# A change to a kernel

A Trainium2 kernel in raw Bass. Each change is traced through the code before it is run; then its result is given, and at the end why.

## The inputs

From the reference program:

~~~python
D_MODEL = 1024
BATCH = 1
SEQ = 256
DEPTH = 2
N_MIXERS = 2
N_SB_LAYERS = (DEPTH + 1) // 2
N_MLA_LAYERS = DEPTH // 2
Q_BLOCK = 128
EPS = 1e-6
SB_HEADS = 16
SB_HEAD_DIM = D_MODEL // SB_HEADS
MLA_HEADS = 16
MLA_Q_LORA = 256
MLA_KV_LORA = 128
MLA_NOPE_DIM = 64
MLA_ROPE_DIM = 32
MLA_V_DIM = 64
ROPE_THETA = 10000.0
D_FF = 2816
FFN_RESIDUAL_WEIGHT = 0.5
N_NORMS_PER_LAYER = 6
N_A_LAYERS = DEPTH // 2
N_B_LAYERS = DEPTH - N_A_LAYERS
M_HEADS = 4
M_DV = D_MODEL // M_HEADS
M_DK = M_DV // 2
M_CHUNK = 64
GATE_CAP = 15.0
M_QK_W = M_HEADS * M_DK
M_V_W = M_HEADS * M_DV
M_IN_COLS = 2 * M_QK_W + 2 * M_V_W + 2 * M_HEADS
M_SPLITS = [M_QK_W, 2 * M_QK_W, 2 * M_QK_W + M_V_W, 2 * M_QK_W + 2 * M_V_W, 2 * M_QK_W + 2 * M_V_W + M_HEADS]
A_HEAD_DIM = 64
A_Q_HEADS = D_MODEL // A_HEAD_DIM
A_KV_HEADS = 4
A_GROUP = A_Q_HEADS // A_KV_HEADS
WINDOW = 128
ROPE_DIM = A_HEAD_DIM // 4
ROPE_THETA_2 = 500000.0
D_FF_2 = 4 * D_MODEL
PLE_DIM = 256
LN_EPS = 1e-5
def setup_inputs(seed=0):
    out = dict(first_inputs(seed))
    for name, value in second_inputs(seed + 1).items():
        if name != "x":
            out[name + "_2"] = value
    return out
def setup_inputs(seed=0):
    import zlib
    import numpy as np
    out = dict(_drawn_inputs(seed))
    spreads = {}
    factors = {'a_b_igate_2': 64.0,
     'a_head_norm_g_2': 36.907,
     'kv_b_2': 8.0,
     'b_b_q_2': 50.167,
     'b_sinks_2': 8.0,
     'b_b_o_2': 4.262,
     'ple_b_gate_2': 8.0}
    for name, (base, spread) in spreads.items():
        noise = np.random.default_rng([zlib.crc32(name.encode()), seed]).standard_normal(out[name].shape)
        drawn = base * np.exp(spread * noise) if base else spread * noise
        out[name] = __import__('jax').numpy.asarray(drawn.astype(out[name].dtype))
    for name, factor in factors.items():
        out[name] = (out[name] * factor).astype(out[name].dtype)
    return out
~~~

## The kernel

This version passes the check below. Parts that the changes do not touch are left out, as marked.

~~~python
from contextlib import ExitStack
import numpy as np
import concourse.bass as bass
from concourse import mybir
F32 = mybir.dt.float32
F32R = mybir.dt.float32r
I32 = mybir.dt.int32
ALU = mybir.AluOpType
ACT = mybir.ActivationFunctionType
AX = mybir.AxisListType
P = 128
S = 256
T = S // P
D = 1024
KD = D // P
BANK = 512
RAW = 2
RING = 4
UNIT = 2048
# ... lines 20 to 23 left out
MG = FF2 // GW
EPS = 1e-6
LN_EPS = 1e-5
HEADS = 16
HD = 64
PAIRS = HEADS // 2
QB = 3 * P
NG = 12 * KD + 3
# ... lines 32 to 36 left out
M_HEADS = 4
# ... lines 38 to 42 left out
MASKED = -1e30
# ... lines 44 to 48 left out
STAGES = ["ffn", "sb", "ffn", "ffn", "mla", "ffn", "mlstm", "mlp", "ple", "swa", "mlp", "ple"]
class Chain:
    def __init__(self, eng, sem):
        self.eng, self.sem, self.n = eng, sem, 0
    def link(self, ins):
        self.n += 1
        ins.then_inc(self.sem, 1)
        self.eng.wait_ge(self.sem, self.n)
# ... lines 57 to 61 left out
def build(nc, a, out):
    ctx = ExitStack()
    with ctx:
        def sb(name, shape, dt=F32):
            return ctx.enter_context(nc.sbuf_tensor(name, shape, dt))
        def sem(name):
            return ctx.enter_context(nc.semaphore(name))
        x = sb("x_rows", [P, T, D])
        xn = sb("scratch_rows", [P, T, D])
        xT = sb("turned_halves", [P, 2, KD, S], F32R)
        xTh, xTl = xT[:, 0], xT[:, 1]
        raw = sb("weights_raw", [P, RAW, UNIT])
        whi = sb("weights_high", [P, RING, UNIT], F32R)
        wlo = sb("weights_low", [P, RING, UNIT], F32R)
# ... lines 76 to 78 left out
        vec = sb("row_vectors", [P, 3, D])
        gain_rows = sb("gain_rows", [NG, P])
        gain_cols = sb("gain_columns", [P, NG])
        ident = sb("identity", [P, P])
# ... lines 83 to 93 stand in the diff
        pos_rows = sb("positions_rows", [4, P])
        pos = sb("positions", [P, 4])
# ... lines 96 to 101 left out
        sinks = sb("sinks", [P, HEADS])
        minus_sinks = sb("minus_sinks", [P, HEADS])
        gate_bias = sb("gate_bias", [P, 2 * M_HEADS])
        acc = ctx.enter_context(nc.psum_tensor("acc", [P, T, D], F32))
# ... lines 106 to 111 stand in the diff
        result = sem("result_ready")
        x_ready = sem("x_ready")
        gains_loaded = sem("gains_loaded")
        gains_turned = sem("gains_turned")
        gains_kept = sem("gains_kept")
        vec_loaded = [sem(f"vec_loaded_{s}") for s in range(3)]
        ident_ready = sem("ident_ready")
# ... lines 119 to 122 left out
        scales_ready = sem("rms_scales_ready")
# ... lines 124 to 127 left out
        turned = sem("turned")
# ... lines 129 to 137 left out
        dve_chain = sem("dve_chain")
        pool_chain = sem("pool_chain")
        pool_order = sem("pool_order")
        out_stored = sem("out_stored")
        pos_loaded = sem("positions_loaded")
        pos_made = sem("positions_float")
        pos_turned = sem("positions_turned")
        angles_ready = sem("angles_ready")
        trig_ready = sem("trig_ready")
        masks_ready = sem("masks_ready")
        freq_ready = sem("frequencies_ready")
        bias_ready = sem("bias_masks_ready")
        sinks_loaded = sem("sinks_loaded")
# ... lines 151 to 157 stand in the diff
        def col_units(w):
            return w.rearrange("(k p) (g n) -> g p k n", p=P, n=GW)
# ... lines 160 to 163 left out
        ffn_in = [[col_units(a["ffn_w_in"][l, f]) for f in range(2)] for l in range(2)]
# ... lines 165 to 173 left out
        VECTORS = [(v, s, j) for s, name in enumerate(STAGES)
# ... lines 175 to 179 left out
        TOTAL = at
        def slot(tensor, u, k):
            return tensor[:, u % tensor.shape[1], :].rearrange("p (k n) -> p k n", k=k)
        NARROW = {}
        for name, U, _ in plan:
# ... lines 185 to 206 left out
        sb_a = work[:, 6144:6144 + 4 * QB].rearrange("p (b n) -> p b n", b=4)
        sb_e = work[:, 7680:7680 + 4 * QB].rearrange("p (b n) -> p b n", b=4)
# ... lines 209 to 246 left out
        NMAX, SUMS, RECIP, SINKX, SMALL = range(5)
        ATT = ("rows_kept_v", "roped", "roped_v", "k_copied", "fill_ready", "fill_a", "fill_v", "v_kept", "scores_ready",
               "max_ready", "probs_ready", "probs_turned", "probs_kept", "out_ready", "sum_read", "sink_exp",
               "squares", "c_rows", "c_turned", "c_high", "c_kept")
# ... lines 251 to 257 stand in the diff
            if j < 6:
                return hTh[:, j // 2, j % 2, r], hTl[:, j // 2, j % 2, r]
# ... lines 260 to 262 left out
        def rope(E, order, rows, sin, cos, n, at, tiles=range(T)):
            heads = rows.shape[2]
# ... lines 265 to 269 left out
            for t in tiles:
                c = cos[:, t, :].unsqueeze(1).broadcast_to([P, heads, n])
                s_ = sin[:, t, :].unsqueeze(1).broadcast_to([P, heads, n])
                for dst, src, by in ((0, x1, c), (1, x2, s_), (2, x2, c), (3, x1, s_)):
                    last = E.tensor_tensor(prods[dst][:, t], src[:, t], by, ALU.mult)
# ... lines 275 to 277 left out
            for t in tiles:
                last = E.tensor_tensor(x1[:, t], prods[0][:, t], prods[1][:, t], ALU.subtract)
                order.count(last)
                last = E.tensor_tensor(x2[:, t], prods[2][:, t], prods[3][:, t], ALU.add)
# ... lines 282 to 287 left out
        def diagonal(ap):
            return ap.rearrange("p (b n) -> p b n", n=P)[:, 0:3:2, :]
# ... lines 290 to 295 stand in the diff
            def ffn(U, l, f):
                w_in, w_out = ffn_in[l][f], ffn_out[l][f]
                for r in range(FG):
                    gate, up, down = ffn_units(U, r)
# ... lines 300 to 320 left out
                        load(U + 2 * h + c, w[h, c], 4, BANK)
            def columns(U, w, col, n):
# ... lines 323 to 337 stand in the diff
                if name == "sb":
                    w_in, w_out = a["sb_w_in"][0], a["sb_w_out"][0]
                    quarters(U, w_in, 2 * D)
                    qk = col_units(w_in[:, 0:2 * D])
# ... lines 342 to 367 left out
                if name == "ple":
                    if s > 1:
                        sp.wait_ge(x_ready, T * (s - 1))
                    sp.dma_start(ple_rows, a["p_2"][n].rearrange("b (t p) n -> p (b t) n", p=P)).then_inc(p_loaded, 16)
                    quarters(U, a["ple_w_gate_2"][n])
# ... lines 373 to 397 stand in the diff
                    ins = nc.gpsimd.memset(inv_freq[:, col + j:col + j + 1], float(f))
                    ins.then_inc(freq_ready, 1)
            for bias in (causal, window):
                nc.gpsimd.memset(bias[:, :], 0.0).then_inc(pool_chain, 1)
            pool.wait_ge(pool_chain, 6)
            for bias in (causal, window):
                d = diagonal(bias[:, :])
                nc.gpsimd.affine_select(out=d, in_=d, compare_op=ALU.is_ge, fill=MASKED, base=0,
# ... lines 406 to 411 stand in the diff
            pool.dma_start(sinks[:, :], a["b_sinks_2"][0].partition_broadcast(P)).then_inc(sinks_loaded, 16)
            def mla_stage():
                pool.wait_ge(trig_ready, 1)
                pool.wait_ge(mla_s["c_kept"], 8)
                pool.dma_start(mla_kT[NOPE:MLA_W, 1:HEADS, :],
                               mla_kT[NOPE:MLA_W, 0:1, :].broadcast_to([ROPE, HEADS - 1, S])).then_inc(mla_s["k_copied"], 16)
# ... lines 418 to 420 left out
            def mlstm_stage(s, nv):
                if s:
                    pool.wait_ge(x_ready, T * s)
# ... lines 424 to 436 left out
            def swa_stage():
# ... lines 438 to 443 left out
                rope(nc.gpsimd, order, swa_q[:, :, 8:HEADS, 0:ROPE2], sin2, cos2, ROPE2 // 2, 8192).then_inc(swa_s["roped"], 1)
            def vectors(upto):
                while sent[0] < min(upto, len(VECTORS)):
                    n = sent[0]
                    if n >= 3:
                        _, s, j = VECTORS[n - 3]
                        if STAGES[s] == "swa" and j < 2:
                            pool.wait_ge(swa_s["rows_kept_v"], (1, 3)[j])
                        else:
                            pool.wait_ge(x_ready, T * (s + 1))
# ... lines 454 to 472 stand in the diff
                    mlstm_stage(s, used)
                if name == "swa":
# ... lines 475 to 478 left out
        def _(pe):
            def wait_unit(u):
                pe.wait_ge(unit_ready, u + 1)
# ... lines 482 to 526 left out
            def joined_half(u, h, bank):
# ... lines 528 to 530 left out
                for k in range(KD):
                    nc.tensor.matmul(both.rearrange("p (c s) -> p c s", c=2), wh[:, k, c], xT[:, :, k, :], start=k == 0, stop=False,
                                     skip_group_check=True)
                for k in range(KD):
                    mm = nc.tensor.matmul(both[:, 0:S], wl[:, k, c], xTh[:, k, :], start=False, stop=k == KD - 1,
                                          skip_group_check=True)
# ... lines 537 to 540 left out
                joined_half(u, 1, bank).then_inc(unit_done, 1)
            def group_rows(u, t, col):
# ... lines 543 to 548 stand in the diff
                return mm
            def open_rows(u, part, turn_second):
                for t in range(T):
                    if t:
# ... lines 553 to 559 stand in the diff
            def turn_hidden(dst, rows):
                for k in range(2):
                    for t in range(T):
                        mm = nc.tensor.transpose(dst[:, k * S + t * P:k * S + (t + 1) * P], rows(k, t), ident[:, :])
# ... lines 564 to 689 left out
            def sb_stage(U, turn_second):
# ... lines 691 to 703 left out
                def out_tile(u, c, k0, t):
                    wait_unit(u)
                    wh, wl = slot(whi, u, 4), slot(wlo, u, 4)
                    for k in range(4):
                        mm = product(acc[:, t, c * BANK:(c + 1) * BANK], sb_out(k0 + k, slice(t * P, (t + 1) * P)),
                                     (wh[:, k, :], wl[:, k, :]), k0 + k == 0, k0 + k == KD - 1)
                    return mm
                def scores(p):
# ... lines 712 to 732 stand in the diff
                        pe.wait_ge(sbs["out_kept"], p - 1)
                    heads = [(acc[HD * e:HD * e + HD, p % 2, :], sb_a[:, (2 * p + e) % 4, :], (2 * p + e) * HD) for e in range(2)]
                    for o, w, at in heads:
                        nc.tensor.matmul(o[:, 0:S], sb_v[:, 0, at:at + HD], w[:, 0:S], start=True, stop=False,
                                         skip_group_check=True)
                    for o, w, at in heads:
                        nc.tensor.matmul(o[:, P:S], sb_v[:, 1, at:at + HD], w[:, S:QB], start=False, stop=True,
                                         skip_group_check=True).then_inc(sbs["out_ready"], 1)
                halves = iter([(n, half) for n in range(8) for half in range(2)])
                def groups(count):
                    for _ in range(count):
                        group(*next(halves))
# ... lines 745 to 751 stand in the diff
                    if p == 5:
# ... lines 753 to 759 left out
                    if p == 6:
                        pe.wait_ge(sbs["out_kept"], PAIRS // 2)
# ... lines 762 to 819 left out
                    nc.tensor.matmul(acc[:, 1, c], p[:, S:QB], v(h, 1), start=False, stop=True).then_inc(sm["out_ready"], 1)
# ... lines 821 to 1007 left out
            def ple_stage(U, n, turn_second):
# ... lines 1009 to 1011 left out
                wh, wl = slot(whi, u, 2), slot(wlo, u, 2)
                for t in range(T):
# ... lines 1014 to 1038 stand in the diff
                        turn(m + 1, x, lambda t: (x_ready, T * (s + 1) - 1 + t), 0)
                if name == "ple":
                    pe.wait_ge(ple_s["kept"], n + 1)
# ... lines 1042 to 1064 left out
        def _(act):
            chain = Chain(act, act_chain)
            A = nc.scalar.activation
            next_unit, sums, first_sums = [0], [0], [0]
            def split(u):
                act.wait_ge(landed[u % RAW], 16 * (u // RAW + 1))
                if u >= RING:
                    act.wait_ge(unit_done, u - RING + 1)
                A(part(whi, u), part(raw, u), ACT.Copy).then_inc(high_ready, 1)
            def split_to(u):
                while next_unit[0] < min(u, TOTAL):
                    split(next_unit[0])
                    next_unit[0] += 1
            def root_mean_square(src, t, at, half=False):
                sums[0] += 1
                A(xn[:, t, :], src, ACT.Square, accum_out=stat[:, at:at + 1]).then_inc(squared, 1)
# ... lines 1081 to 1089 stand in the diff
                          ACT.Copy).then_inc(turned_high, 1)
                    else:
                        for k in (2 * b, 2 * b + 1):
                            ins = A(xTh[:, k, r], wk[:, b, t * S + (k % 2) * P:t * S + (k % 2 + 1) * P], ACT.Copy,
                                    scale=gain[:, k:k + 1])
                        ins.then_inc(turned_high, 1)
            def keep_mixed(name, o, pairs):
                for b in pairs:
                    act.wait_ge(mix_turned, KD // 2 * o + b + 1)
# ... lines 1099 to 1112 stand in the diff
                root_mean_square(acc[:, 0, :], 0, 0, half)
                if scaled:
                    act.wait_ge(x_ready, T * s - 1)
# ... lines 1116 to 1123 left out
                if scaled:
                    act.wait_ge(x_ready, T * s)
                    root_mean_square(x[:, 1, :], 1, 5)
                keep_turned(m, gain, 1)
            def leave_norm(norms, U, m):
                act.preload_act_table_set("sqrt_and_others")
                for t in range(T):
# ... lines 1131 to 1133 left out
                    if t == 0:
                        keep_turned(m, None, 0)
                        split_to(U + 3)
# ... lines 1137 to 1146 stand in the diff
                    keep_turned(m, None, 1)
            def hidden_step(h, back, bank, source, buffer, func, unit, splits, sums):
# ... lines 1149 to 1153 left out
                if sums:
                    act.wait_ge(summed, sums)
                    A(hid[:, buffer, :], source, func).then_inc(act_ready, 1)
                else:
                    A(hid[:, buffer, :], wk[:, bank, :], func).then_inc(act_ready, 1)
# ... lines 1159 to 1190 left out
            def mlp(U, H, F, n):
# ... lines 1192 to 1200 left out
                A(hTh[:, 1].rearrange("p k s -> p (k s)"), wk[:, 0, :], ACT.Copy).then_inc(ple_s["high"], 1)
            def sb_stage(U):
                def keep_k(j):
                    act.wait_ge(unit_done, U + 6 + 2 * j)
                    A(sb_k[:, 2 * j:2 * j + 2, :].rearrange("p j s -> p (j s)"), sb_rows(2 * j + 1),
                      ACT.Copy).then_inc(sbs["k_kept"], 1)
                def logs(h):
                    act.wait_ge(sbs["abs_ready"], h + 1)
                    e = sb_e[:, h % 4, :]
                    chain.link(A(e, e, ACT.Exp, scale=-1.0))
                    A(e, e, ACT.Ln, bias=1.0).then_inc(sbs["log_ready"], 1)
                def weights(h):
# ... lines 1213 to 1219 stand in the diff
                split_to(U + 8)
                for p in range(PAIRS + 3):
                    if p < PAIRS:
                        logs(2 * p)
                        logs(2 * p + 1)
                    if 1 <= p <= PAIRS:
                        weights(2 * p - 2)
                        weights(2 * p - 1)
                    if p in (1, 3, 5):
                        keep_k((p + 1) // 2)
                    split_to(U + 9 + min(p, 7))
                    if p >= 2 and p - 2 < PAIRS:
                        pair_high(p - 2)
                split_to(U + 18)
# ... lines 1234 to 1300 left out
            def mlstm_stage(U, o):
# ... lines 1302 to 1326 left out
                for h in range(M_HEADS):
                    act.wait_ge(ml["bounded"], h + 1)
                    A(ml_decay[:, h, :], ml_decay[:, h, :], ACT.Exp).then_inc(ml["decay_ready"], 1)
# ... lines 1330 to 1335 left out
            def swa_stage(U, o):
                split_to(U + 7)
                keep_fills(swa_s, range(0, 2), 0, swa_kT, HD, 2)
                keep_fills(swa_s, range(2, 6), 0, swa_qT, HD, 2)
                split_to(U + 8)
# ... lines 1341 to 1346 stand in the diff
            for s, (name, U, n) in enumerate(plan + [(None, TOTAL, 0)]):
                scaled = name in ("ffn", "sb", "mla")
                gain = None
                if scaled:
                    col = {"ffn": (6 * (n // 2) + 4 * (n % 2)), "sb": 2, "mla": 8}[name] * KD
                    gain = gain_cols[:, col:col + KD]
                if before is None:
                    enter_first(m, gain)
                if before in ("ffn", "sb", "mla"):
                    if s == 1:
                        act.wait_ge(angles_ready, 1)
                        A(trig[:, :], angle[:, :], ACT.Sin).then_inc(trig_ready, 1)
# ... lines 1359 to 1387 left out
        def _(dve):
            chain = Chain(dve, dve_chain)
            V = nc.vector
            next_unit = [0]
            def split(u):
                dve.wait_ge(high_ready, u + 1)
                V.tensor_tensor(part(wlo, u), part(raw, u), part(whi, u).bitcast(F32), ALU.subtract).then_inc(unit_ready, 1)
            def split_to(u):
# ... lines 1396 to 1404 stand in the diff
                                        xTh[:, 2 * b:2 * b + 2, r].bitcast(F32), ALU.subtract).then_inc(turned_kept, 1)
                    else:
                        for k in (2 * b, 2 * b + 1):
                            ins = V.scalar_tensor_tensor(xTl[:, k, r], wk[:, b, t * S + (k % 2) * P:t * S + (k % 2 + 1) * P],
                                                         gain[:, k:k + 1], xTh[:, k, r].bitcast(F32),
                                                         ALU.mult, ALU.subtract)
                        ins.then_inc(turned_kept, 1)
            def keep_mixed(name, o, pairs):
                for b in pairs:
                    dve.wait_ge(mix_high, KD // 2 * o + b + 1)
                    V.tensor_tensor(xTl[:, 2 * b:2 * b + 2, :].rearrange("p k s -> p (k s)"), mix_bank(name, b),
                                    xTh[:, 2 * b:2 * b + 2, :].rearrange("p k s -> p (k s)").bitcast(F32),
                                    ALU.subtract).then_inc(mix_kept, 1)
# ... lines 1418 to 1421 left out
            def scale_rows(t):
                wait_std()
                y = stat[:, 32 + t:33 + t]
                chain.link(V.reciprocal(y, stat[:, 6 + t:7 + t]))
                V.tensor_scalar(scales[:, t, :], ident[:, :], y, None, ALU.mult).then_inc(scales_ready, 1)
            def wait_result(s, U, t):
                if t == 0:
                    dve.wait_ge(result, s)
# ... lines 1430 to 1441 stand in the diff
                    wait_result(s, U, t)
                    dve.wait_ge(squared, stds[0] + 1)
                    chain.count(V.tensor_tensor(xn[:, t, :], acc[:, t, :], vec[:, nv % 3, :], ALU.mult))
                def add(t):
                    V.scalar_tensor_tensor(x[:, t, :], xn[:, t, :], stat[:, 8 + t:9 + t], x[:, t, :],
                                           ALU.mult, ALU.add).then_inc(x_ready, 1)
# ... lines 1448 to 1516 left out
            def mlp(U, H, n):
# ... lines 1518 to 1532 left out
                V.tensor_tensor(hTl[:, 1].rearrange("p k s -> p (k s)"), wk[:, 0, :],
                                hTh[:, 1].rearrange("p k s -> p (k s)").bitcast(F32), ALU.subtract).then_inc(ple_s["kept"], 1)
            def sb_stage(U):
                def keep_q(j):
                    dve.wait_ge(unit_done, U + 5 + 2 * j)
                    V.tensor_scalar(sb_q[:, 2 * j:2 * j + 2, :].rearrange("p j s -> p (j s)"), sb_rows(2 * j),
                                    HD ** -0.5, None, ALU.mult).then_inc(sbs["q_kept"], 1)
                def absolute(h):
                    dve.wait_ge(sbs["z_ready"], h + 1)
                    if h >= 4:
                        dve.wait_ge(sbs["logits_ready"], h - 3)
                    V.tensor_scalar(sb_e[:, h % 4, :].bitcast(I32), wk[:, h % 4, 0:QB].bitcast(I32), 0x7fffffff, None,
                                    ALU.bitwise_and).then_inc(sbs["abs_ready"], 1)
                def softplus(h):
# ... lines 1547 to 1558 stand in the diff
                    ins = V.tensor_copy(sb_v[:, t, :], acc[:, t, :])
# ... lines 1560 to 1566 stand in the diff
                        absolute(2 * p)
                        absolute(2 * p + 1)
                        softplus(2 * p)
                        softplus(2 * p + 1)
                    if p in (0, 2, 4):
                        keep_q(p // 2 + 1)
                    split_to(U + 9 + min(p, 7))
                    if p >= 2 and p - 2 < PAIRS:
                        pair_low(p - 2)
                split_to(U + 18)
# ... lines 1577 to 1837 left out
            def leave_ple(s, U, n, nv, m):
                dve.wait_ge(vec_loaded[nv % 3], 16 * (nv // 3 + 1))
                for t in range(T):
                    if t == 0:
                        dve.wait_ge(result, s)
                    else:
# ... lines 1844 to 1850 stand in the diff
                        dve.wait_ge(ple_s["projected"], n + 1)
# ... lines 1852 to 1854 left out
                    return V.tensor_tensor(xn[:, t, :], xn[:, t, :], by, ALU.mult)
                def add(t):
# ... lines 1857 to 1865 stand in the diff
                    keep_turned(m, None, 1)
                    split_to(U + 3)
# ... lines 1868 to 1875 stand in the diff
                for col, t, f, n in ((0, 0, 0, 16), (16, 1, 0, 16), (32, 2, 16, 8), (40, 3, 16, 8)):
                    chain.link(V.tensor_scalar(angle[:, col:col + n], inv_freq[:, f:f + n], pos[:, t:t + 1], None, ALU.mult))
                chain.link(V.tensor_copy(angle[:, 48:96], angle[:, 0:48]))
                chain.link(V.tensor_scalar(turns[:, 0:48], angle[:, 0:48], INV_TURN, None, ALU.mult))
                chain.link(V.tensor_scalar(turns[:, 48:96], angle[:, 48:96], INV_TURN, 0.25, ALU.mult, ALU.add))
                chain.link(V.tensor_copy(turns_i[:, :], turns[:, :]))
                chain.link(V.tensor_copy(turns[:, :], turns_i[:, :]))
                for part in TURN_PARTS:
# ... lines 1884 to 1892 stand in the diff
                scaled = name in ("ffn", "sb", "mla")
                gain = None
                if scaled:
                    col = {"ffn": (6 * (n // 2) + 4 * (n % 2)), "sb": 2, "mla": 8}[name] * KD
                    gain = gain_cols[:, col:col + KD]
# ... lines 1898 to 1921 left out
                    mlstm_stage(U, outs)
# ... lines 1923 to 1929 stand in the diff
                    if name == "swa":
# ... lines 1931 to 1945 left out
~~~

## The check

Each version is built for the chip and then run in the instruction-level simulator with its race detector on. The run must end, and the outputs must be finite and agree with the reference within bounds. A version can fail by a data race, a semaphore race, a deadlock, NaN or inf, wrong values, a read of memory that it has not written, or a refusal by the build. The simulator fills memory that was never written with NaN and refuses most reads of bytes that still belong to an earlier tile.

## Change 1, to the kernel above

~~~diff
--- before.py
+++ after.py
@@ -83,11 +83,14 @@
         scales = sb("rms_scales", [P, T, P])
         eps = sb("eps", [P, 3])
         stat = sb("stat", [P, 64])
+        with nc.sbuf_tensor("work_front", [P, 9216], F32), nc.sbuf_tensor("softplus_halves", [P, 2, 4, QB], F32R) as halves, \
+                nc.sbuf_tensor("exact_masks", [P, 4, P], F32R) as sb_masks:
+            sb_high, sb_low = halves[:, 0], halves[:, 1]
         work = sb("work", [P, 13312])
         probs_T = sb("probs_turned", [P, 2, QB])
         neg_tri = sb("minus_lower", [P, P])
         neg_ones = sb("minus_ones", [P, P])
-        later = sb("later_mask", [P, P])
+        later = sb("later_bias", [P, P])
         causal = sb("causal_bias", [P, QB])
         window = sb("window_bias", [P, QB])
         pos_i = sb("positions_int", [4, P], I32)
@@ -106,6 +109,9 @@
         wk = ctx.enter_context(nc.psum_tensor("wk", [P, 4, BANK], F32))
         landed = [sem(f"unit_landed_{s}") for s in range(RAW)]
         high_ready = sem("unit_high_ready")
+        first_landed = sem("first_half_landed")
+        first_high = sem("first_half_high")
+        first_low = sem("first_half_low")
         unit_ready = sem("unit_ready")
         unit_done = sem("unit_done")
         x_loaded = [sem(f"x_loaded_{t}") for t in range(T)]
@@ -151,7 +157,7 @@
         mixed = sem("mixed")
         sbs = {n: sem("sb_" + n) for n in (
             "v_kept", "q_kept", "k_kept", "z_ready", "abs_ready", "log_ready", "softplus_ready", "logits_ready",
-            "raw_ready", "weights_ready", "out_ready", "out_high", "out_kept")}
+            "weights_ready", "masks_kept", "out_ready", "out_high", "out_kept")}
         block = ctx.enter_context(nc.Block())
         x_d = a["x"].rearrange("b (t p) d -> p (b t) d", p=P)
         out_d = out.rearrange("b (t p) d -> p (b t) d", p=P)
@@ -251,7 +257,8 @@
         mla_s = {n: sem("mla_" + n) for n in ATT + ("in_ready", "q_rows", "v_first")}
         swa_s = {n: sem("swa_" + n) for n in ATT}
         p_loaded = sem("ple_rows_loaded")
-        ple_s = {n: sem("ple_" + n) for n in ("turned", "high", "kept", "biased", "gate", "projected", "times")}
+        ple_s = {n: sem("ple_" + n) for n in ("turned", "high", "kept", "biased", "gate", "projected", "half_projected", "times")}
+        half_ready = sem("last_half_ready")
         whole = work[:, 12288:12800]
         ple_rows = work[:, 12800:13312].rearrange("p (t n) -> p t n", t=T)
         def sb_out(j, r=slice(0, S)):
@@ -290,6 +297,8 @@
         @block.sync
         def _(sp):
             def load(u, src, k, n):
+                if u == 0:
+                    return
                 if u >= RAW:
                     sp.wait_ge(unit_ready, u - RAW + 1)
                 sp.dma_start(slot(raw, u, k)[:, :, 0:n], src).then_inc(landed[u % RAW], 16)
@@ -323,15 +332,11 @@
                 w = col_units(w[:, col:col + n * GW])
                 for j in range(n):
                     load(U + j, w[j], 8, GW)
-            for t in range(T):
-                sp.dma_start(x[:, t, :], x_d[:, t, :]).then_inc(x_loaded[t], 16)
-            sp.dma_start(gain_rows[0:12 * KD, :], g.rearrange("l n (k p) -> (l n k) p", p=P)).then_inc(gains_loaded, 16)
-            sp.dma_start(gain_rows[12 * KD:12 * KD + 2, :],
-                         a["mla_q_norm"].rearrange("l (k p) -> (l k) p", p=P)).then_inc(gains_loaded, 16)
-            sp.dma_start(gain_rows[12 * KD + 2:NG, :], a["mla_kv_norm"]).then_inc(gains_loaded, 16)
-            for t in range(2):
-                sp.dma_start(pos_i[2 * t:2 * t + 2, :], a[("positions", "positions_2")[t]].rearrange(
-                    "b (t p) -> (b t) p", p=P)).then_inc(pos_loaded, 16)
+            first = slot(raw, 0, 8)
+            sp.dma_start(x[:, 0, :], x_d[:, 0, :]).then_inc(x_loaded[0], 16)
+            sp.dma_start(first[:, 0:4, :], ffn_in[0][0][0][:, 0:4, :]).then_inc(first_landed, 16)
+            sp.dma_start(first[:, 4:8, :], ffn_in[0][0][0][:, 4:8, :]).then_inc(landed[0], 16)
+            sp.dma_start(x[:, 1, :], x_d[:, 1, :]).then_inc(x_loaded[1], 16)
             for s, (name, U, n) in enumerate(plan):
                 if name == "ffn":
                     ffn(U, n // 2, n % 2)
@@ -373,25 +378,32 @@
                     load(U + 4, row_units(a["ple_w_proj_2"][n])[0], 2, D)
                 if name == "mlp":
                     mlp(U, n)
-            for t in range(T):
-                sp.wait_ge(x_ready, T * (len(STAGES) - 1) + t + 1)
-                sp.dma_start(out_d[:, t, :], x[:, t, :]).then_inc(out_stored, 16)
-            sp.wait_ge(out_stored, 16 * T)
+            last = T * (len(STAGES) - 1)
+            sp.wait_ge(x_ready, last + 1)
+            sp.dma_start(out_d[:, 0, :], x[:, 0, :]).then_inc(out_stored, 16)
+            sp.wait_ge(half_ready, 1)
+            sp.dma_start(out_d[:, 1, 0:BANK], x[:, 1, 0:BANK]).then_inc(out_stored, 16)
+            sp.wait_ge(x_ready, last + 2)
+            sp.dma_start(out_d[:, 1, BANK:D], x[:, 1, BANK:D]).then_inc(out_stored, 16)
+            sp.wait_ge(out_stored, 48)
         @block.gpsimd
         def _(pool):
             for j, value in enumerate((EPS, 4 * EPS, LN_EPS)):
                 nc.gpsimd.memset(eps[:, j:j + 1], value).then_inc(eps_ready, 1)
+            for t in range(2):
+                pool.dma_start(pos_i[2 * t:2 * t + 2, :], a[("positions", "positions_2")[t]].rearrange(
+                    "b (t p) -> (b t) p", p=P)).then_inc(pos_loaded, 16)
             nc.gpsimd.memset(ident[:, :], 0.0).then_inc(pool_chain, 1)
             pool.wait_ge(pool_chain, 1)
             nc.gpsimd.affine_select(out=ident[:, :], in_=ident[:, :], compare_op=ALU.not_equal, fill=1.0,
                                     base=0, pattern=[[-1, P]], channel_multiplier=1).then_inc(ident_ready, 1)
             nc.gpsimd.memset(neg_tri[:, :], -1.0).then_inc(pool_chain, 1)
             nc.gpsimd.memset(neg_ones[:, :], -1.0).then_inc(pool_chain, 1)
-            nc.gpsimd.memset(later[:, :], 1.0).then_inc(pool_chain, 1)
+            nc.gpsimd.memset(later[:, :], 0.0).then_inc(pool_chain, 1)
             pool.wait_ge(pool_chain, 4)
             nc.gpsimd.affine_select(out=neg_tri[:, :], in_=neg_tri[:, :], compare_op=ALU.is_ge, fill=0.0,
                                     base=0, pattern=[[-1, P]], channel_multiplier=1).then_inc(masks_ready, 1)
-            nc.gpsimd.affine_select(out=later[:, :], in_=later[:, :], compare_op=ALU.is_gt, fill=0.0,
+            nc.gpsimd.affine_select(out=later[:, :], in_=later[:, :], compare_op=ALU.is_gt, fill=MASKED,
                                     base=0, pattern=[[1, P]], channel_multiplier=-1).then_inc(masks_ready, 1)
             for col, theta, width in ((0, 10000.0, ROPE), (16, 500000.0, ROPE2)):
                 for j, f in enumerate(inverse_frequencies(theta, width)):
@@ -406,6 +418,7 @@
                                         pattern=[[0, 2], [-1, P]], channel_multiplier=1).then_inc(bias_ready, 1)
             nc.gpsimd.affine_select(out=window[:, P:S], in_=window[:, P:S], compare_op=ALU.is_gt, fill=MASKED, base=0,
                                     pattern=[[1, P]], channel_multiplier=-1).then_inc(bias_ready, 1)
+            pool.wait_ge(unit_ready, RING)
             for j, b in enumerate(("a_b_igate_2", "a_b_fgate_2")):
                 pool.dma_start(gate_bias[:, j * M_HEADS:(j + 1) * M_HEADS],
                                a[b][0].partition_broadcast(P)).then_inc(ml["bias_loaded"], 16)
@@ -454,19 +467,10 @@
                     v = VECTORS[n][0]
                     pool.dma_start(vec[:, n % 3, 0:v.shape[0]], v.partition_broadcast(P)).then_inc(vec_loaded[n % 3], 16)
                     sent[0] += 1
-            def sb_stage():
-                for h in range(HEADS):
-                    pool.wait_ge(sbs["raw_ready"], h + 1)
-                    d = diagonal(sb_a[:, h % 4, :])
-                    nc.gpsimd.affine_select(out=d, in_=d, compare_op=ALU.is_gt, fill=0.0, base=0,
-                                            pattern=[[0, 2], [1, P]], channel_multiplier=-1,
-                                            ).then_inc(sbs["weights_ready"], 1)
             order = Chain(pool, pool_order)
             sent, used = [0], 0
             for s, (name, U, n) in enumerate(plan):
                 vectors(used + 3)
-                if name == "sb":
-                    sb_stage()
                 if name == "mla":
                     mla_stage()
                 if name == "mlstm":
@@ -543,6 +547,8 @@
                 wh, wl = slot(whi, u, 8), slot(wlo, u, 8)
                 r = slice(t * P, (t + 1) * P)
                 for k in range(KD):
+                    if u == 0 and t == 0 and k == 4:
+                        wait_unit(0)
                     wait_turned(k, t)
                     mm = product(acc[:, t, col:col + GW], (xTh[:, k, r], xTl[:, k, r]),
                                  (wh[:, k, :], wl[:, k, :]), k == 0, k == KD - 1)
@@ -553,7 +559,10 @@
                         turn_second()
                     for j in range(2):
                         if t == 0:
-                            wait_unit(u + j)
+                            if u + j:
+                                wait_unit(u + j)
+                            else:
+                                pe.wait_ge(first_low, 1)
                         mm = part(j, t)
                         if t:
                             mm.then_inc(unit_done, 1)
@@ -712,21 +721,27 @@
                     pe.wait_ge(sbs["q_kept"], p // 2 + 1)
                     pe.wait_ge(sbs["k_kept"], p // 2 + 1)
                     if p >= 2:
-                        pe.wait_ge(sbs["raw_ready"], 2 * p - 2)
+                        pe.wait_ge(sbs["weights_ready"], 2 * p - 2)
                     heads = [(wk[:, (2 * p + e) % 4, :], sb_q[HD * e:HD * e + HD, p, :], sb_k[HD * e:HD * e + HD, p, :])
                              for e in range(2)]
                     for z, q, k in heads:
                         nc.tensor.matmul(z[:, 0:S], k[:, 0:P], q, start=True, stop=False, skip_group_check=True)
                     for z, q, k in heads:
-                        nc.tensor.matmul(z[:, S:QB], k[:, P:S], q[:, P:S], start=False, stop=False,
+                        nc.tensor.matmul(z[:, S:QB], k[:, P:S], q[:, P:S], start=False, stop=False, skip_group_check=True)
+                    for z, q, k in heads:
+                        nc.tensor.matmul(diagonal(z[:, 0:QB]), sb_masks[:, 2, :],
+                                         sb_masks[:, 3, :].unsqueeze(1).broadcast_to([P, 2, P]), start=False, stop=False,
                                          skip_group_check=True).then_inc(sbs["z_ready"], 1)
                 def tails(h):
                     pe.wait_ge(sbs["softplus_ready"], h + 1)
-                    z, sp = wk[:, h % 4, :], sb_e[:, h % 4, :]
-                    nc.tensor.matmul(z[:, 0:S], neg_tri[:, :], sp[:, 0:S], start=False, stop=False, skip_group_check=True)
-                    nc.tensor.matmul(z[:, P:S], neg_ones[:, :], sp[:, S:QB], start=False, stop=False, skip_group_check=True)
-                    nc.tensor.matmul(z[:, S:QB], neg_tri[:, :], sp[:, S:QB], start=False, stop=True,
-                                     skip_group_check=True).then_inc(sbs["logits_ready"], 1)
+                    z = wk[:, h % 4, :]
+                    for half in (sb_high, sb_low):
+                        sp = half[:, h % 4, :]
+                        nc.tensor.matmul(z[:, P:S], sb_masks[:, 1, :], sp[:, S:QB], start=False, stop=False,
+                                         skip_group_check=True)
+                        mm = nc.tensor.matmul(z[:, 0:QB], sb_masks[:, 0, :], sp, start=False, stop=half is sb_low,
+                                              skip_group_check=True)
+                    mm.then_inc(sbs["logits_ready"], 1)
                 def values(p):
                     pe.wait_ge(sbs["weights_ready"], 2 * p + 2)
                     if p >= 2:
@@ -745,7 +760,7 @@
                 groups(4)
                 pe.wait_ge(sbs["v_kept"], 1)
                 groups(1)
-                pe.wait_ge(masks_ready, 2)
+                pe.wait_ge(sbs["masks_kept"], 1)
                 behind = {0: 2, 1: 2, 2: 1, 3: 2, 4: 3}
                 for p in range(PAIRS):
                     scores(p)
@@ -1014,25 +1029,29 @@
                     r = slice(t * P, (t + 1) * P)
                     if t:
                         pe.wait_ge(ple_s["biased"], T * n + 1)
-                    for k in range(2):
-                        for c in range(2):
+                    for c in range(2):
+                        for k in range(2):
                             q = slice(c * BANK, (c + 1) * BANK)
                             dst = acc[:, 0, q] if t else wk[:, c, :]
                             mm = product(dst, (hTh[:, 1, k, r], hTl[:, 1, k, r]),
                                          (wh[:, k, q], wl[:, k, q]), k == 0, k == 1)
+                        if t and c == 0:
+                            mm.then_inc(ple_s["half_projected"], 1)
                     mm.then_inc(unit_done if t else ple_s["projected"], 1)
             pe.wait_ge(ident_ready, 1)
+            for _ in range(7):
+                nc.tensor.matmul(acc[:, 0, 0:P], ident[:, :], ident[:, :], start=True, stop=True)
             pe.wait_ge(gains_loaded, 48)
-            nc.tensor.transpose(wk[:, 3, 0:NG], gain_rows[:, :], ident[0:NG, 0:NG]).then_inc(gains_turned, 1)
-            pe.wait_ge(pos_made, 1)
-            nc.tensor.transpose(wk[:, 2, 0:4], pos_rows[:, :], ident[0:4, 0:4]).then_inc(pos_turned, 1)
-            pe.wait_ge(gains_kept, 2)
+            nc.tensor.transpose(acc[:, 1, BANK:BANK + NG], gain_rows[:, :], ident[0:NG, 0:NG]).then_inc(gains_turned, 1)
             m = rows = hidden = outs = 0
             for s, (name, U, n) in enumerate(plan):
                 scaled = name in ("ffn", "sb", "mla")
                 def turn_rows(t, m=m, s=s, rows=rows, scaled=scaled):
                     turn(m, x, lambda t: (scales_ready, T * rows + t + 1) if scaled else (x_ready, T * s - 1 + t), t, scaled)
-                def turn_second(turn_rows=turn_rows):
+                def turn_second(turn_rows=turn_rows, s=s):
+                    if s == 0:
+                        pe.wait_ge(pos_made, 1)
+                        nc.tensor.transpose(acc[:, 1, BANK:BANK + 4], pos_rows[:, :], ident[0:4, 0:4]).then_inc(pos_turned, 1)
                     turn_rows(1)
                 def between(s=s, m=m):
                     if plan[s + 1][0] == "mlstm":
@@ -1081,9 +1100,9 @@
                 act.wait_ge(squared, sums[0])
                 A(stat[:, at + 2:at + 3], stat[:, at:at + 1], ACT.Sqrt, scale=(4.0 if half else 1.0) / D,
                   bias=eps[:, 1:2] if half else eps[:, 0:1]).then_inc(std_ready, 1)
-            def keep_turned(m, gain, t):
+            def keep_turned(m, gain, t, pairs=range(KD // 2)):
                 r = slice(t * P, (t + 1) * P)
-                for b in range(KD // 2):
+                for b in pairs:
                     act.wait_ge(turned, KD * m + 4 * t + b + 1)
                     if gain is None:
                         A(xTh[:, 2 * b:2 * b + 2, r], wk[:, b, t * S:(t + 1) * S].rearrange("p (k s) -> p k s", k=2),
@@ -1099,14 +1118,21 @@
                     A(xTh[:, 2 * b:2 * b + 2, :].rearrange("p k s -> p (k s)"), mix_bank(name, b),
                       ACT.Copy).then_inc(mix_high, 1)
             def enter_first(m, gain):
-                for t in range(T):
-                    act.wait_ge(x_loaded[t], 16)
-                    root_mean_square(x[:, t, :], t, 4 + t)
+                act.wait_ge(x_loaded[0], 16)
+                root_mean_square(x[:, 0, :], 0, 4)
+                act.wait_ge(first_landed, 16)
+                A(slot(whi, 0, 8)[:, 0:4, :], slot(raw, 0, 8)[:, 0:4, :], ACT.Copy).then_inc(first_high, 1)
                 act.wait_ge(gains_kept, 1)
-                for t in range(T):
-                    split_to(t + 1)
-                    keep_turned(m, gain, t)
-                    split_to(t + 2)
+                keep_turned(m, gain, 0, range(2))
+                act.wait_ge(landed[0], 16)
+                A(slot(whi, 0, 8)[:, 4:8, :], slot(raw, 0, 8)[:, 4:8, :], ACT.Copy).then_inc(high_ready, 1)
+                next_unit[0] = 1
+                keep_turned(m, gain, 0, range(2, KD // 2))
+                split_to(2)
+                act.wait_ge(x_loaded[1], 16)
+                root_mean_square(x[:, 1, :], 1, 5)
+                keep_turned(m, gain, 1)
+                split_to(3)
             def leave_rms(s, half, U, m, gain, scaled):
                 act.preload_act_table_set("sqrt_and_others")
                 act.wait_ge(result, s)
@@ -1137,10 +1163,11 @@
                 keep_turned(m, None, 1)
             def leave_ple(n, U, m):
                 act.preload_act_table_set("sigmoid_and_others")
-                split_to(U + 2)
                 for t in range(T):
                     act.wait_ge(ple_s["biased"], T * n + t + 1)
                     A(xn[:, t, :], xn[:, t, :], ACT.Sigmoid).then_inc(ple_s["gate"], 1)
+                    if t == 0:
+                        split_to(U + 2)
                 if U < TOTAL:
                     keep_turned(m, None, 0)
                     split_to(U + 3)
@@ -1213,7 +1240,7 @@
                     act.wait_ge(sbs["logits_ready"], h + 1)
                     if h >= 4:
                         act.wait_ge(sbs["out_ready"], h - 3)
-                    A(sb_a[:, h % 4, :], wk[:, h % 4, 0:QB], ACT.Exp).then_inc(sbs["raw_ready"], 1)
+                    A(sb_a[:, h % 4, :], wk[:, h % 4, 0:QB], ACT.Exp).then_inc(sbs["weights_ready"], 1)
                 split_to(U + 7)
                 keep_k(0)
                 act.preload_act_table_set("natural_log_exp_and_others")
@@ -1341,6 +1368,10 @@
                 attention("swa", o, swa_s, True)
                 split_to(U + 10)
             m = hidden = norms = opened = outs = 0
+            act.dma_start(gain_rows[0:12 * KD, :], g.rearrange("l n (k p) -> (l n k) p", p=P)).then_inc(gains_loaded, 16)
+            act.dma_start(gain_rows[12 * KD:12 * KD + 2, :],
+                          a["mla_q_norm"].rearrange("l (k p) -> (l k) p", p=P)).then_inc(gains_loaded, 16)
+            act.dma_start(gain_rows[12 * KD + 2:NG, :], a["mla_kv_norm"]).then_inc(gains_loaded, 16)
             act.preload_act_table_set("sqrt_and_others")
             act.wait_ge(eps_ready, 3)
             before = None
@@ -1396,9 +1427,9 @@
                 while next_unit[0] < min(u, TOTAL):
                     split(next_unit[0])
                     next_unit[0] += 1
-            def keep_turned(m, gain, t):
+            def keep_turned(m, gain, t, pairs=range(KD // 2)):
                 r = slice(t * P, (t + 1) * P)
-                for b in range(KD // 2):
+                for b in pairs:
                     dve.wait_ge(turned_high, KD * m + 4 * t + b + 1)
                     if gain is None:
                         V.tensor_tensor(xTl[:, 2 * b:2 * b + 2, r], wk[:, b, t * S:(t + 1) * S].rearrange("p (k s) -> p k s", k=2),
@@ -1430,12 +1461,26 @@
                 else:
                     dve.wait_ge(unit_done, U)
             def enter_first(m, gain):
-                for t in range(T):
-                    scale_rows(t)
-                for t in range(T):
-                    split_to(t + 1)
-                    keep_turned(m, gain, t)
-                    split_to(t + 2)
+                def first_half(c, after, done):
+                    k = slice(4 * c, 4 * c + 4)
+                    dve.wait_ge(after, 1)
+                    V.tensor_tensor(slot(wlo, 0, 8)[:, k, :], slot(raw, 0, 8)[:, k, :], slot(whi, 0, 8)[:, k, :].bitcast(F32),
+                                    ALU.subtract).then_inc(done, 1)
+                dve.wait_ge(ident_ready, 1)
+                scale_rows(0)
+                gains()
+                first_half(0, first_high, first_low)
+                dve.wait_ge(gains_kept, 1)
+                keep_turned(m, gain, 0, range(2))
+                positions()
+                first_half(1, high_ready, unit_ready)
+                next_unit[0] = 1
+                keep_turned(m, gain, 0, range(2, KD // 2))
+                split_to(2)
+                scale_rows(1)
+                keep_turned(m, gain, 1)
+                positions_turned()
+                split_to(3)
             def leave_rms(s, U, nv, m, gain, scaled, ahead):
                 dve.wait_ge(vec_loaded[nv % 3], 16 * (nv // 3 + 1))
                 def weighted(t):
@@ -1547,12 +1592,17 @@
                     dve.wait_ge(sbs["log_ready"], h + 1)
                     e = sb_e[:, h % 4, :]
                     chain.link(V.scalar_tensor_tensor(e, wk[:, h % 4, 0:QB], 0.0, e, ALU.max, ALU.add))
-                    V.tensor_tensor(diagonal(e), diagonal(e), later[:, :].unsqueeze(1).broadcast_to([P, 2, P]),
-                                    ALU.mult).then_inc(sbs["softplus_ready"], 1)
+                    high = sb_high[:, h % 4, :]
+                    chain.link(V.tensor_copy(high, e))
+                    V.tensor_tensor(sb_low[:, h % 4, :], e, high.bitcast(F32), ALU.subtract).then_inc(sbs["softplus_ready"], 1)
                 def pair_low(j):
                     dve.wait_ge(sbs["out_high"], j + 1)
                     V.tensor_tensor(sb_out(j)[1], acc[:, j % 2, 0:S], sb_out(j)[0].bitcast(F32),
                                     ALU.subtract).then_inc(sbs["out_kept"], 1)
+                dve.wait_ge(masks_ready, 2)
+                for m, mask in enumerate((neg_tri, neg_ones, ident, later)):
+                    ins = V.tensor_copy(sb_masks[:, m, :], mask[:, :])
+                ins.then_inc(sbs["masks_kept"], 1)
                 split_to(U + 6)
                 dve.wait_ge(unit_done, U + 4)
                 for t in range(T):
@@ -1560,7 +1610,6 @@
                 ins.then_inc(sbs["v_kept"], 1)
                 split_to(U + 7)
                 keep_q(0)
-                dve.wait_ge(masks_ready, 2)
                 split_to(U + 8)
                 for p in range(PAIRS + 3):
                     if p < PAIRS:
@@ -1844,7 +1893,7 @@
                         dve.wait_ge(unit_done, U - 1)
                     V.tensor_tensor(xn[:, t, :], acc[:, t, :], vec[:, nv % 3, :], ALU.add).then_inc(ple_s["biased"], 1)
                     if t == 0:
-                        split_to(U + 2)
+                        split_to(U + 1)
                 def times(t):
                     dve.wait_ge(ple_s["gate"], T * n + t + 1)
                     if t == 0:
@@ -1857,9 +1906,21 @@
                     V.tensor_tensor(x[:, t, :], x[:, t, :], xn[:, t, :], ALU.add).then_inc(x_ready, 1)
                 chain.link(times(0))
                 add(0)
+                if U == TOTAL:
+                    dve.wait_ge(ple_s["gate"], T * n + 2)
+                    for c, done in enumerate((half_ready, x_ready)):
+                        q = slice(c * BANK, (c + 1) * BANK)
+                        if c:
+                            dve.wait_ge(unit_done, U)
+                        else:
+                            dve.wait_ge(ple_s["half_projected"], n + 1)
+                        chain.link(V.tensor_tensor(xn[:, 1, q], xn[:, 1, q], acc[:, 0, q], ALU.mult))
+                        V.tensor_tensor(x[:, 1, q], x[:, 1, q], xn[:, 1, q], ALU.add).then_inc(done, 1)
+                    return
                 times(1).then_inc(ple_s["times"], 1)
                 if U < TOTAL:
                     keep_turned(m, None, 0)
+                    split_to(U + 2)
                 dve.wait_ge(ple_s["times"], n + 1)
                 add(1)
                 if U < TOTAL:
@@ -1868,8 +1929,9 @@
             def positions():
                 dve.wait_ge(pos_loaded, 32)
                 V.tensor_copy(pos_rows[:, :], pos_i[:, :]).then_inc(pos_made, 1)
+            def positions_turned():
                 dve.wait_ge(pos_turned, 1)
-                V.tensor_copy(pos[:, :], wk[:, 2, 0:4]).then_inc(gains_kept, 1)
+                V.tensor_copy(pos[:, :], acc[:, 1, BANK:BANK + 4]).then_inc(gains_kept, 1)
             def angles():
                 dve.wait_ge(gains_kept, 2)
                 dve.wait_ge(freq_ready, 24)
@@ -1884,9 +1946,9 @@
                     chain.link(V.scalar_tensor_tensor(angle[:, :], turns[:, :], -part, angle[:, :], ALU.mult, ALU.add))
                 chain.link(V.tensor_scalar(angle[:, 48:96], angle[:, 48:96], float(np.pi / 2), None, ALU.add))
                 V.tensor_scalar(angle[:, :], angle[:, :], SIN_MAX, -SIN_MAX, ALU.min, ALU.max).then_inc(angles_ready, 1)
-            dve.wait_ge(gains_turned, 1)
-            V.tensor_copy(gain_cols[:, :], wk[:, 3, 0:NG]).then_inc(gains_kept, 1)
-            positions()
+            def gains():
+                dve.wait_ge(gains_turned, 1)
+                V.tensor_copy(gain_cols[:, :], acc[:, 1, BANK:BANK + NG]).then_inc(gains_kept, 1)
             m = hidden = norms = nv = outs = 0
             before = None
             for s, (name, U, n) in enumerate(plan + [(None, TOTAL, 0)]):
@@ -1923,7 +1985,7 @@
                 if name == "swa":
                     swa_stage(U, outs, nv)
                 if name == "ple":
-                    split_to(U + 6)
+                    split_to(U + 5)
                 if name in ("mla", "mlstm", "swa"):
                     keep_mixed(name, outs, range(2, KD // 2))
                     outs += 1
~~~

### Trace

1. Hunks in order.
- `work_front`, `halves` and `sb_masks` are allocated and released before `work`; `later` is renamed.
- New semaphores: `first_landed`, `first_high`, `first_low`, `masks_kept`, `half_projected`, `half_ready`; `raw_ready` goes.
- SP: unit 0 loads in two halves, gain and position loads leave this queue, and the output is stored in three DMAs.
- Pool: position DMAs, `later` as 0/-1e30, a wait on `unit_ready` 4, and `sb_stage` removed.
- PE: half-unit waits, mask matmuls in `scores`, split tails, `c` outermost in the ple projection, seven warm-up matmuls, gain and position transposes into `acc` bank 3.
- ACT: `enter_first` reordered, `pairs`, splits moved in `leave_ple`, Exp increments `weights_ready`, gain DMAs.
- DVE: `first_half`, `softplus` split, `masks_kept` copies, splits moved, last-stage halves, `gains`, `positions_turned`.

2. Overlay bytes. `work_front` covers columns 0..9215, `halves` is 2*4*384 = 3072 columns (9216..12287), and `sb_masks` is 512 (12288..12799). If the released space is handed to `work` next, all lie inside its 13312 columns. `sb_a` is 6144..7679 and `sb_e` is 7680..9215, so neither is touched. `sb_masks` shares columns with `whole`, but `ple_rows` begins at 12800. The other views of `work` are left out; q, k and v of 2048 columns each would fill 0..6143. Nothing printed that is live in sb collides.

3. Unit 0. SP sends `first[:, 0:4]` to `first_landed` and `first[:, 4:8]` to `landed[0]`, each +16. Unit 2 brings `landed[0]` to 32, the value `split(2)` awaits. Can unit 2 overwrite raw slot 0 early? Its load waits `unit_ready` 1, which only `first_half(1, high_ready, unit_ready)` gives. That follows DVE's first subtract and both ACT copies. The slot is protected.

4. PE on unit 0: it waits `first_low` 1, runs k = 0..3, and at k = 4 executes `wait_unit(0)`. `first_low` follows `first_high`, so both whi and wlo of k 0..3 are written. The t = 1 pass relies on the earlier waits of the same queue.

5. Start-up liveness. DVE: `scale_rows(0)` needs ACT's Sqrt; then `gains()` needs `gains_turned`. PE gives that after `gains_loaded` 48, from three ACT DMAs issued before ACT waits on anything of the stage. PE then turns x row 0 on `scales_ready` 1. ACT waits `gains_kept` 1, keeps pairs 0,1, copies the second half, and keeps pairs 2,3. DVE keeps the same order, with `positions()` and the second subtract in between. ACT `split_to(2)` precedes the second root mean square, and DVE `split_to(2)` precedes `scale_rows(1)`. PE's `turn_second` needs `pos_made` (DVE, already passed) and `scales_ready` 2. No cycle appears. Stat columns are 4,6 and then 5,7, matching `6 + t`.

6. Bank 3 of `acc`. The position transpose overwrites columns that `gains()` reads. It waits `pos_made`, which DVE increments behind the gain copy, so that read is over. A harder question: `positions_turned()` reads `acc[:, 1, BANK:BANK + 4]` after `keep_turned(m, gain, 1)`, and PE no longer waits `gains_kept` 2. Rows t = 1 write `acc[:, 1, col:col+GW]` once the halves are kept. If col stays below 512 for j = 0,1, this is bank 2 and there is neither overlap nor bank conflict. If one part used bank 3, it would be unordered. The ffn `part` is left out. With GW = 256 (2048 columns over k = 8), two parts fit one bank exactly. Later bank 3 writers need hidden data that DVE keeps behind this read in its queue. This place stays the least certain.

7. The warm-ups write `acc[:, 0, 0:P]`, which nobody reads before `start=k == 0` overwrites it. Their operand `ident` is behind `ident_ready`.

8. Pool's `wait_ge(unit_ready, RING)` blocks later DMAs, `vectors` included. Reaching 4 takes splits of units 0..3, raw slots freed at `unit_ready` 1 and 2, and no `unit_done`, since u < RING. Row vectors first matter in leaving stage 0. Masks, frequencies and biases precede the wait.

9. Mask matmul. lhsT is the identity, rhs is `later` repeated twice, and the output is blocks 0 and 2 of 384 columns, both diagonal. Contracting gives `later[p, j]`: 0 for j > p, otherwise -1e30. Element counts are [128, 2, 128] on each side. The bank's bits were cleared by `start=True` on 0..255, then set on 0..255 and 256..383, so the matmul accumulates. All factors are finite, so zero times -1e30 makes no NaN. Operands are float32r on both sides, written by `tensor_copy` into float32r.

10. Masked entries: abs gives 1e30, Exp of -1e30 gives 0, Ln(1+0) is 0, and max(z,0)+0 is 0, equal to the old product with the 0/1 mask. The final Exp of about -1e30 gives 0, replacing Pool's select. Other users of `later`, if any, are not printed.

11. Tails. Old regions: neg_tri on 0..255 and 256..383, neg_ones from 256..383 into 128..255. The new pair covers exactly those, for high and low. The high/low sum restores e closely, and -1 and 0 are exact.

12. Slot reuse, h = 4: `absolute(4)` waits `logits_ready` 1, thus tails(0) is complete before `sb_high` slot 0 is rewritten. The e-to-high-to-low chain has `chain.link` waits, which the Trainium skill's VectorE page on same-engine read-after-write calls for. `sb_a` slot 0 at h = 4 waits `out_ready` 1. Scores p = 2 waits `weights_ready` 2; p = 7 waits 12, heads 0..11, the last being the banks' former users 10 and 11. Values p = 7 waits 16, and ACT increments 16 times.

13. `masks_kept`: DVE waits `masks_ready` 2; `neg_ones` was finished before Pool's `pool_chain` 4; `ident` was awaited in `enter_first`. PE waits once ahead of scores. The loop name `m` is local to `sb_stage`.

14. Ple, inner stage. U' = U+5. DVE reaches `unit_ready` U', so raw for unit U'+1 may load. ACT, after gate 0, splits U'+1; this needs `unit_done` U'-2, which gate units supply without waiting on this ACT step. DVE's `split_to(U'+1)` needs only ACT's split of U', which ACT makes in the ple stage, before it waits for `biased`. `split_to(U'+2)` comes after kept row 0, and PE needs it only for its second part.

15. Last ple. c = 0 reads bank 0 after `half_projected` 2 while PE writes bank 1: different banks, as the skill's PSUM page requires. c = 1 waits `unit_done` TOTAL. `x_ready` ends at last+2, `half_ready` at 1, and stores sum to 48. The early return drops only `times`, whose printed waiter is DVE itself in the skipped part.

16. ACT's use of `g` assumes no local of that name in its block, and the unprinted lines do not show one. Six new semaphores replace one; the total cannot be formed.

17. Weighing. No printed line gives a fault. The riskiest access is the position read from bank 3 beside the t = 1 row products; the transpose side is closed by `pe.wait_ge(pos_made, 1)`, and the other side rests on the opening columns staying in bank 2. The forecast is a pass.

Verdict before the run: it passes the check (chance of passing: 79 in 100).

### Result

The version passed the check. It also gave the right result on a Trainium2 chip.

## Why change 1 passed

A near version failed with a data race:

~~~text
RaceCondition: Single-core race (core 0)
READ(identity) without proper synchronization with prior op WRITE(identity) which is Pool instruction #12, but this READ is only synchronized with Pool instructions through #7.
Prior Instruction I-589 :  PL TensorScalarAffineSelect out=[dt.float32@identity_set:[[128, 128], [1, 128]]] in=[R[Pool_val_1065353216_590], dt.float32@identity_set:[[128, 128], [1, 128]]] base=0 pattern=[[-1, 128]] channel_multiplier=1 compare_op=AluOpType.not_equal fill_value=nan  update:S[ident_ready]++1
[cut]
~~~

From that version to this one:

~~~diff
--- before.py
+++ after.py
@@ -1052,5 +1052,5 @@
                     if s == 0:
                         pe.wait_ge(pos_made, 1)
-                        nc.tensor.transpose(acc[:, 0, BANK:BANK + 4], pos_rows[:, :], ident[0:4, 0:4]).then_inc(pos_turned, 1)
+                        nc.tensor.transpose(acc[:, 1, BANK:BANK + 4], pos_rows[:, :], ident[0:4, 0:4]).then_inc(pos_turned, 1)
                     turn_rows(1)
                 def between(s=s, m=m):
@@ -1467,4 +1467,5 @@
                     V.tensor_tensor(slot(wlo, 0, 8)[:, k, :], slot(raw, 0, 8)[:, k, :], slot(whi, 0, 8)[:, k, :].bitcast(F32),
                                     ALU.subtract).then_inc(done, 1)
+                dve.wait_ge(ident_ready, 1)
                 scale_rows(0)
                 gains()
@@ -1931,5 +1932,5 @@
             def positions_turned():
                 dve.wait_ge(pos_turned, 1)
-                V.tensor_copy(pos[:, :], acc[:, 0, BANK:BANK + 4]).then_inc(gains_kept, 1)
+                V.tensor_copy(pos[:, :], acc[:, 1, BANK:BANK + 4]).then_inc(gains_kept, 1)
             def angles():
                 dve.wait_ge(gains_kept, 2)
~~~

The most exposed read is `V.tensor_scalar(scales[:, t, :], ident[:, :], ...)` in `scale_rows(0)`. In the old kernel DVE ran `dve.wait_ge(gains_turned, 1)` before `enter_first`. PE raises that semaphore only after `pe.wait_ge(ident_ready, 1)`, so the identity was ordered transitively. The change moves that wait into `gains()`, called after `scale_rows(0)`. What remains is the std wait, reached through ACT's `act.wait_ge(eps_ready, 3)`, which covers Pool's eps memsets but not the later `affine_select`. The added `dve.wait_ge(ident_ready, 1)` closes the gap.

The near version lacks that line. Its message names the `affine_select` that raises `ident_ready` as Pool #12 and a READ(identity) synchronized only through #7. The reader is not named; it is likely this DVE read, with #7 likely the last eps memset. The rule comes from the code and the message: a read of what another engine wrote needs a wait covering the producer. The Trainium skill's overview says likewise that engines synchronize only through semaphores.

The near diff also moves the position transpose and its read from `acc[:, 0, BANK:BANK + 4]` to `acc[:, 1, BANK:BANK + 4]`. The message says nothing of it, and that location with the identity wait present is not run.

The trace in hindsight. The forecast was right, but no step tested the decisive read. Step 5 passed over `scale_rows(0)` with "needs ACT's Sqrt" and checked liveness only. Step 13 says "`ident` was awaited in `enter_first`", which is true, but uses it only for the mask copies.

Recounted: overlay columns 9216, 3072 and 512 end at 12799; scores at p = 7 wait 12; stores sum to 48.

Step 6 rested on the left-out `part`, step 2 on unprinted views of `work`, and step 16 on unseen names and space. The pass settles for the simulator that bank 3 is ordered and that names and space suffice; the chip run adds a right result.

To carry over. When start-up work is reordered so that a read moves ahead of a wait that ordered it transitively, list each operand of the moved instruction and find the wait that now covers its producer, constants such as an identity included.
